# A change to a kernel

A Trainium2 kernel in raw Bass. Each change is traced through the code before it is run; then its result is given, and at the end why.

## The inputs

From the reference program:

~~~python
D_MODEL = 2048
BATCH = 1
SEQ = 256
DEPTH = 2
CHUNK = 64
N_A = max(1, DEPTH // 2)
N_B = DEPTH - N_A
EPS = 1e-6
PLE_DIM = 256
D_FF = 4 * D_MODEL
SSM_EXPAND = 2
D_INNER = SSM_EXPAND * D_MODEL
SSM_HEADDIM = 64
SSM_HEADS = D_INNER // SSM_HEADDIM
SSM_GROUPS = 8
SSM_STATE = 128
CONV_W = 4
GN = SSM_GROUPS * SSM_STATE
CONV_DIM = D_INNER + 2 * GN
IN_PROJ_DIM = D_INNER + CONV_DIM + SSM_HEADS
MLA_HEADS = 16
QK_NOPE = 128
QK_ROPE = 64
QK_HEAD = QK_NOPE + QK_ROPE
V_HEAD = 128
Q_LORA = 512
KV_LORA = 512
ROPE_THETA = 10000.0
Q_BLOCK = 128
kernel_name = 'yoco_mamba2_mla_hybrid'
~~~

The reference program's inputs, by name, type and shape:

~~~text
x: float32 [1, 256, 2048]
p: float32 [2, 1, 256, 256]
positions: int32 [1, 256]
ln_mix: float32 [2, 2048]
ln_mlp: float32 [2, 2048]
mlp_w1: float32 [2, 2048, 8192]
mlp_w2: float32 [2, 8192, 2048]
ple_norm: float32 [2, 2048]
ple_gate_w: float32 [2, 2048, 2048]
ple_proj_w: float32 [2, 256, 2048]
ssm_in_w: float32 [1, 2048, 10304]
ssm_conv_w: float32 [1, 4, 6144]
ssm_conv_b: float32 [1, 6144]
ssm_dt_bias: float32 [1, 64]
ssm_a_log: float32 [1, 64]
ssm_d: float32 [1, 64]
ssm_norm: float32 [1, 4096]
ssm_out_w: float32 [1, 4096, 2048]
kv_in_norm: float32 [2048]
w_dkv: float32 [2048, 512]
ckv_norm: float32 [512]
w_kr: float32 [2048, 64]
w_uk: float32 [512, 2048]
w_uv: float32 [512, 2048]
k_nope_norm: float32 [128]
k_rope_norm: float32 [64]
w_dq: float32 [1, 2048, 512]
cq_norm: float32 [1, 512]
w_uq: float32 [1, 512, 3072]
q_nope_norm: float32 [1, 128]
q_rope_norm: float32 [1, 64]
mla_out_w: float32 [1, 2048, 2048]
~~~

## The kernel

This version passes the check below. Parts that the changes do not touch are left out, as marked.

~~~python
import math
from contextlib import ExitStack
from itertools import chain
import numpy as np
import concourse.bass as bass
from concourse import mybir
F32, F32R, BF16, I32, U16 = mybir.dt.float32, mybir.dt.float32r, mybir.dt.bfloat16, mybir.dt.int32, mybir.dt.uint16
ALU, ACT, AX = mybir.AluOpType, mybir.ActivationFunctionType, mybir.AxisListType
P = 128
TOK, NT = 256, 2
D = 2048
KT = D // P
D_FF = 4 * D
PLE = 256
EPS = 1e-6
D_INNER, HEADS, HDIM, GROUPS, STATE, CONV_W = 2 * D, 64, 64, 8, 128, 4
# ... lines 17 to 22 left out
MH, NOPE, ROPE, VH, LORA = 16, 128, 64, 128, 512
QH = NOPE + ROPE
HALF = ROPE // 2
QUADS, QUAD = 4, 4
THETA = 10000.0
SCALE = float(QH) ** -0.5
NB = D // 512
# ... lines 30 to 45 left out
SEVENS = 2, 5
SEVEN_TICKS = [sum(4 if m in SEVENS else 2 for m in range(n)) for n in range(KT // 2 + 1)]
# ... lines 48 to 55 left out
V_MIX, V_MLP, V_PLE, V_KVIN, V_CKV, V_CQ, V_KN, V_QN = 0, 32, 64, 96, 112, 116, 120, 121
# ... lines 57 to 61 left out
class Walk:
# ... lines 63 to 78 left out
    def skip(self, name, n=1):
        self.k[name] = self.k.get(name, 0) + n
def trunk_kernel(nc, x, p, positions, ln_mix, ln_mlp, mlp_w1, mlp_w2, ple_norm, ple_gate_w, ple_proj_w,
# ... lines 82 to 85 left out
    with ctx:
# ... lines 87 to 91 left out
        h = sb("h", [P, NT, D])
        xa_both = sb("xa", [P, KT, 2, TOK], F32R)
        xa = xa_both[:, :, 0], xa_both[:, :, 1]
        ya = sb("ya_hi", [P, KT, TOK], F32R), sb("ya_lo", [P, KT, TOK], F32R)
        ya_bytes = 4 * KT * TOK
# ... lines 97 to 118 left out
        r_sb, sq_sb, tmp = sb("r_sb", [P, NT, 512]), sb("sq_sb", [P, NT, 512]), sb("tmp", [P, 4, TOK])
# ... lines 120 to 161 left out
        prj = part(NT, D)
# ... lines 163 to 170 left out
        k_t, q_t = (v[:, :, :].rearrange("p t n -> p (t n)").rearrange("p (a b) -> p a b", a=QUAD)
# ... lines 172 to 201 left out
        first_tmp = (tmp[:, :, :], k_t, q_t, tmp[:, :, :])
# ... lines 203 to 205 left out
        S = {n: sem(n) for n in (
# ... lines 207 to 214 left out
            "wd",
# ... lines 216 to 226 left out
            "cf",
# ... lines 228 to 302 left out
        def c512(start):
            return slice(start, start + 512)
# ... lines 305 to 311 left out
        def _(sp):
# ... lines 313 to 318 left out
            def unit(weight, cols, r0=0, jobs=None):
                v = row_tiles(weight)
                for k in range(KT // 2):
                    load(v[:, r0 + 2 * k:r0 + 2 * k + 2, cols])
                    for job in (jobs or {}).get(k, ()):
                        job()
            def rows_of_pair(weight, n, r0=0, jobs=None):
                v = row_tiles(weight)
                tick = 0
                for m in range(KT // 2):
                    for k in range(2):
                        load(v[:, r0 + 2 * m + k, 512 * n:512 * n + 1024].rearrange("p (c n) -> p c n", c=2))
                        for job in (jobs or {}).get(tick, ()):
                            job()
                        tick += 1
                    if m in SEVENS:
                        w.skip("G", 2)
                        tick += 2
# ... lines 337 to 363 left out
            def out_blocks_in(blocks, jobs=None):
                v = row_tiles(out_w)
                for m, (u, _) in enumerate(blocks):
                    g, n = divmod(u, NB)
                    for k in range(2):
                        load(v[:, 4 * g + 2 * k:4 * g + 2 * k + 2, c512(512 * n)])
                        for job in (jobs or {}).get(2 * m + k, ()):
# ... lines 371 to 377 left out
            def first_chunk(k):
                load(first[:, 2 * k:2 * k + 2, c512(COL_B)])
            sp.dma_start(vrows[0:ln_mix.shape[0] * KT, 0], ln_mix.rearrange("l (a b) -> (l a) b", b=P))\
                .then_inc(S["mix"], 16)
            for k in range(KT // 2):
                first_chunk(k)
                if k in (2, 4):
                    blk = k // 2 + 1
                    sp.dma_start(h[:, :, c512(512 * blk)], x_in[:, :, c512(512 * blk)]).then_inc(s_x[blk], 16)
            for n, v in enumerate((ssm_dt_bias[0], ssm_a_log[0], ssm_d[0], q_rope_norm[0], k_rope_norm)):
                sp.dma_start(bc[:, n], v.partition_broadcast(P)).then_inc(S["loads"], 16)
            sp.dma_start(pos_i[:, :], positions[0].rearrange("(t p) -> p t", p=P),
                         allow_slow_non_contiguous=True).then_inc(S["loads"], 16)
            load(row_tiles(in_w)[:, :, COL_DT:COL_DT + HEADS], narrow)
            for n in range(1, 4):
                unit(in_w, c512(COL_B + 512 * n), jobs={3: [turn_rows]} if n > 1 else None)
            unit(in_w, c512(COL_X), jobs={3: [turn_rows]})
            unit(in_w, c512(COL_Z), jobs={3: [turn_rows, conv_rows(0)]})
            unit(in_w, c512(COL_X + GW), jobs={4: [lags], 5: [last_lag]})
            unit(in_w, c512(COL_Z + GW), jobs={3: [conv_rows(1)]})
            for r, blocks in enumerate(OUT_ROUNDS):
                x_cols, z_cols = c512(COL_X + GW * (r + 2)), c512(COL_Z + GW * (r + 2))
                n = 2 * len(blocks)
                out_blocks_in(blocks, {4: [lags]})
                unit(in_w, x_cols, jobs={0: [last_lag] if r == 0 else [lags] if n == 4 else [], 7 - n: [last_lag] if r else []})
                if r < GROUPS - 3:
                    unit(in_w, z_cols, jobs={3: [conv_rows(r + 2)]})
            out_blocks_in(OUT_TAIL[0], {0: [conv_rows(GROUPS - 1)]})
            unit(in_w, c512(COL_Z + GW * (GROUPS - 1)), jobs={0: [lags], 3: [last_lag]})
            for blocks in OUT_TAIL[1:]:
                out_blocks_in(blocks)
            def turn_block():
                n = w.tick("wd")
                words, turned = words_of_two[n % 2], turned_of_two[n % 2]
                sp.wait_ge(S["wd"], n + 1)
                for t in range(NT):
                    sp.dma_start_transpose(turned[:, :, :, t * P:t * P + P].rearrange("p s f n -> p (s f) n"),
                                           words[:, t].rearrange("p s n -> p (s n)")).then_inc(s_turned[n % 2], 16)
            def mlp(layer):
                up, down = mlp_w1[layer], mlp_w2[layer]
                u = row_tiles(up)
                for m, (j, k) in enumerate(UP_FIRST):
                    load(u[:, 2 * k:2 * k + 2, c512(512 * j)])
# ... lines 421 to 433 stand in the diff
                    else:
                        unit(down, c512(2 * 512), q * KT)
                        unit(down, c512(3 * 512), q * KT, {2: [turn_block], 7: [turn_block]})
            def gates(layer):
                v = row_tiles(ple_proj_w[layer])
                for n in range(NB):
                    load(v[:, :, c512(512 * n)])
                g = row_tiles(ple_gate_w[layer])
                for m, (n, k) in enumerate(DOWN_FIRST):
                    load(g[:, 2 * k:2 * k + 2, c512(512 * n)])
                    if m in (1, 9):
                        turn_block()
                unit(ple_gate_w[layer], c512(2 * 512))
                unit(ple_gate_w[layer], c512(3 * 512), 0, {3: [turn_block], 6: [turn_block]} if layer == 0 else None)
            mlp(0)
            gates(0)
            unit(w_dq[0], c512(0), 0, {5: [turn_block]})
            load(row_tiles(w_kr), narrow)
            unit(w_dkv, c512(0))
            uq, uk, uv = row_tiles(w_uq[0]), row_tiles(w_uk), row_tiles(w_uv)
            def q_heads(i):
                for col, cols in ((0, 512), (512, Q2)):
                    for k in range(2):
                        load(uq[:, 2 * k:2 * k + 2, i * (QUAD * QH) + col:i * (QUAD * QH) + col + cols],
                             lambda v, cols=cols: v[:, :, 0:cols])
            def kv_heads(i):
                for v in (uk, uv):
                    for k in range(2):
                        load(v[:, 2 * k:2 * k + 2, c512(i * 512)])
            wo = row_tiles(mla_out_w[0])
            def out_rows(tiles, blocks):
                for n in blocks:
                    for k in tiles:
                        load(wo[:, k:k + 2, c512(512 * n)])
# ... lines 468 to 483 left out
            for n in range(NB - 1):
                sp.wait_ge(S["hadd"], done + n)
                sp.dma_start(o[:, :, c512(512 * n)], h[:, :, c512(512 * n)]).then_inc(S["outd"], 16)
            for n, (t, a, b) in enumerate(LAST_PIECES):
                cols = slice(D - 512 + a, D - 512 + b)
# ... lines 489 to 492 left out
        def _(pool):
# ... lines 494 to 498 left out
            values = (-0.5, EPS, 1.0 / D, 1.0 / LORA, 1.0 / NOPE, 1.0 / ROPE)
# ... lines 500 to 546 left out
            def stream_root(n):
# ... lines 548 to 551 left out
                last = root(rstd[:, n], D, rstd[:, n])
# ... lines 553 to 602 left out
        def _(act):
# ... lines 604 to 624 left out
            def unit(jobs=None, halves=8, cols=512, gains=None):
                before = w.k.get("G", 0)
                for n in range(halves):
                    if gains is None:
                        split(cols)
                    else:
                        split_gained(gains + 2 * n)
                    for job in (jobs or {}).get(n, ()):
                        job(before)
            def split_made(made, cols=1024):
                g = w.tick("G")
                act.wait_ge(S["tc"], w.k["tc"] + made)
# ... lines 637 to 639 left out
            def pair_unit(jobs=None):
                before = w.k["G"]
                def after(tick):
                    for job in (jobs or {}).get(tick, ()):
                        job(before)
                for m in range(KT // 2):
                    tick = SEVEN_TICKS[m]
                    if m in SEVENS:
                        w.skip("tc", 3)
                        w.land(w.k["G"])
                        split_made(-1)
                        after(tick)
                        split()
                        after(tick + 1)
                        split_made(-2)
                        after(tick + 2)
                        split_made(0, 512)
                        after(tick + 3)
                    else:
                        for k in range(2):
                            split()
                            after(tick + k)
            def sums_hi(n):
                def job(before=None):
                    act.wait_ge(S["ss"], w.tick("ss") + 1)
                    act.activation(xs_both[:, n, 0], r_sb[:, 1], ACT.Copy).then_inc(S["xh"], 1)
                return job
            def first_shared(bank):
                def job(before):
                    act.wait_ge(S["used"], before + SEVEN_TICKS[SEVENS[-1]] + 3)
                    act.wait_ge(S["sv"], w.tick("p1"))
                    act.activation(tmp[:, 0:2, :].rearrange("p a n -> p (a n)"), acc[bank][0][:, :], ACT.Copy)\
                        .then_inc(S["p1"], 1)
                return job
# ... lines 674 to 698 left out
            def sums(n, blk, event="hadd"):
                def job(before=None):
                    if event == "hadd":
                        act.wait_ge(S["hadd"], w.at("hadd", w.tick("hadd") + 1))
                    squares(lambda t: h[:, t, c512(512 * blk)], lambda t: ssq[:, n, t, blk:blk + 1], "sums")
# ... lines 704 to 706 left out
            def join_up(before=None):
# ... lines 708 to 713 left out
            def words_of(blk, ahead=1):
                def job(before=None):
                    n = w.tick("wd")
# ... lines 717 to 720 left out
                    for t in range(NT):
                        src = h[:, t, c512(512 * blk)].bitcast(U16).rearrange("p (n s) -> p s n", s=2)
                        last = act.activation(words[:, t], src, ACT.Copy)
                    last.then_inc(S["wd"], 1)
# ... lines 725 to 728 left out
            act.dma_start(h[:, :, c512(512)], x_in[:, :, c512(512)]).then_inc(s_x[1], 16)
# ... lines 730 to 851 left out
                unit({1 if BLOCKS[r] == 2 else 0: [x_silu] if r else [], 3: [decays], 5: [cb_between]})
                unit({3: [y_sums], 4: [rows_out(X_PAIR[r])], 7: [y_hi((r + 1) % 2)]}, halves=8 if r < GROUPS - 3 else 12)
            unit({0: [exponents(0)], 1: [exponents(1)], 3: [x_silu], 4: [decays], 6: [cb_between]})
            unit({2: [gate_z("A")], 3: [y_sums], 7: [y_hi(1)]})
            w.skip("hadd", 4 * (GROUPS - 1))
            unit({7: [sums(1, 0), act_hi(tiles(xa, 0))]})
            def mlp(layer, pp, first):
                n = 1 + 3 * layer
                w.skip("tr", 2 + layer)
                def unzip(j, up_banks, back=0):
                    def job(before):
                        n = w.tick("wd")
                        words = words_of_two[n % 2]
                        act.wait_ge(S["used"], before - back)
                        act.wait_ge(S["jn"], n - 1)
                        for t in range(NT):
                            last = act.activation(words[:, t], halfwords(up_banks[j % 2], t), ACT.Copy)
                        last.then_inc(S["wd"], 1)
                    return job
                def unzip_sums(c):
                    def job(before):
                        n = w.tick("wd")
                        words = words_of_two[n % 2]
                        act.wait_ge(S["cf"], w.tick("cf") + 1)
                        act.wait_ge(S["jn"], n - 1)
                        for t in range(NT):
                            src = shared_sums[t][c].bitcast(U16).rearrange("p (n s) -> p s n", s=2)
                            last = act.activation(words[:, t], src, ACT.Copy)
                        last.then_inc(S["wd"], 1)
                    return job
                def up_hi(j):
                    return act_hi(tiles(ya, j), q_t, "sq")
                one, two = (pp[0], "M"), (pp[1], "T")
                unit(first, halves=16)
# ... lines 886 to 897 stand in the diff
                act.dma_start(p_sb, p[layer, 0].rearrange("(t p) n -> p t n", p=P)).then_inc(S["pin"], 16)
                w.skip("jn", 4 * 4 + 2 + layer)
                w.skip("tr", 2)
                unit({3: [words_of(0), sums(n + 1, 0)], 7: [act_hi(tiles(xa, 0)), words_of(1), sums(n + 1, 1)]})
                unit({1: [act_hi(pt[0][:, :, :], tp[:, 0:2, :], "Tp")],
                      5: [act_hi(tiles(xa, 1)), words_of(2), sums(n + 1, 2)]})
            def gates(layer, pp):
                n = 2 + 3 * layer
                def product(j):
                    return take(lambda t: prj[:, t, c512(512 * j)], (pp[0], "M", pp[1], "M")[j], "pj", late=j + 1)
                def gate(j):
                    take_gate = take(lambda t: r_sb[:, t], pp[j % 2], "gs", ACT.Sigmoid, n)
                    def job(before):
                        if layer and j:
                            act.wait_ge(S["hadd"], w.at("hadd", w.tick("hadd") + 1))
                        take_gate(before)
                    return job
                def own_before(job, back):
                    return lambda before: job(before - back)
                unit({2: [act_hi(tiles(xa, 2))], 3: [product(0)]}, halves=4)
                unit({0: [own_before(product(1), 4)], 1: [own_before(product(2), 4), words_of(3), sums(n, 3)],
                      2: [own_before(product(3), 4)], 6: [act_hi(tiles(xa, 3))]}, halves=16)
                act.wait_ge(S["rs"], n + 1)
                w.skip("tr", 2)
                if layer == 0:
                    w.skip("tr", 3)
                    w.skip("jn", NB)
                    w.skip("Th", NB + 3)
                    unit({1: [own_before(gate(0), 2)], 3: [words_of(0), sums(n + 1, 0)], 4: [gate(1)],
                          6: [words_of(1), sums(n + 1, 1)]})
                    unit({0: [act_hi(tiles(ya, 0), joined, "jn")], 3: [act_hi(tiles(ya, 1), joined, "jn"), gate(2)],
                          5: [words_of(2), sums(n + 1, 2)]})
                    unit({2: [act_hi(tiles(ya, 2), joined, "jn")], 3: [gate(3)],
                          6: [sums(n + 1, 3), act_hi(tiles(ya, 3), tp[:, :, :], "Th")]}, gains=V_MIX + 16)
# ... lines 932 to 939 left out
            mlp(0, "BA", {1: [act_hi(tiles(xa, 1))], 2: [words_of(2, 2)], 4: [words_of(3, 3), sums_hi(2)], 6: [sums(1, 1)],
                          7: [act_hi(tiles(xa, 2))], 8: [sums_hi(3)], 9: [sums(1, 2)], 10: [act_hi(tiles(xa, 3))],
# ... lines 942 to 1000 left out
            def q_copy():
                copied(q_t, vt[:, V_QN:V_QN + 1])
# ... lines 1003 to 1035 left out
            w.skip("ahi", -2)
# ... lines 1037 to 1149 left out
            w.skip("hadd", 2 * NB)
            unit({4: [act_hi(tiles(xa, 0)), sums(4, 0)], 5: [words_of(1, 1)]}, halves=7)
            mlp(1, "AB", {0: [words_of(2, 2)], 3: [act_hi(tiles(xa, 1))], 4: [words_of(3, 3)],
                          5: [sums_hi(2)], 6: [act_hi(tiles(xa, 2))], 7: [sums_hi(3)], 8: [sums(4, 1)],
# ... lines 1154 to 1156 left out
        def _(dve):
# ... lines 1158 to 1188 left out
            def unit(jobs=None, halves=8, cols=512, gains=None):
                before = w.k.get("G", 0)
                for n in range(halves):
                    if gains is None:
                        rest(cols)
                    else:
                        rest_gained(gains + 2 * n)
                    for job in (jobs or {}).get(n, ()):
                        job(before)
# ... lines 1198 to 1206 left out
            def pair_unit(jobs=None):
                before = w.k["G"]
                made = [before + SEVEN_TICKS[m] for m in SEVENS]
                def first_differences(g):
                    for n in (g, g + 1):
                        dve.wait_ge(s_raw[n % RAW], w.lands(n))
                    a, b, into = g % RAW, (g + 1) % RAW, raw[:, (g + 2) % RAW]
                    if a < b:
                        last = dve.tensor_tensor(into, raw[:, a:b + 1, 1], raw[:, a], ALU.subtract)
                    else:
                        dve.tensor_tensor(into[:, 0], raw[:, a, 1], raw[:, a, 0], ALU.subtract)
                        last = dve.tensor_tensor(into[:, 1], raw[:, b, 1], raw[:, a, 1], ALU.subtract)
                    signal(last, "tc")
                def second_sums(g):
                    a, b, made_first = raw[:, g % RAW], raw[:, (g + 1) % RAW], raw[:, (g + 2) % RAW]
                    dve.wait_ge(S["tc"], w.k["tc"])
                    signal(dve.tensor_tensor(a[:, 1], a[:, 0], made_first[:, 1], ALU.add), "tc")
                    dve.wait_ge(S["tc"], w.k["tc"])
                    signal(dve.tensor_tensor(raw[:, (g + 3) % RAW, 0], b[:, 0], a[:, 1], ALU.subtract), "tc")
                def after(tick):
                    for g in made:
                        if before + tick == g - 2:
                            first_differences(g)
                        elif before + tick == g - 1:
                            second_sums(g)
                    for job in (jobs or {}).get(tick, ()):
                        job(before)
                for m in range(KT // 2):
                    tick = SEVEN_TICKS[m]
                    if m in SEVENS:
                        for k in range(2):
                            w.land(w.k["G"])
                            rest_made()
                            after(tick + k)
                        rest_made()
                        after(tick + 2)
                        rest_made(P)
                        after(tick + 3)
                    else:
                        for k in range(2):
                            rest()
                            after(tick + k)
            def x_sums_of_seven(n, first):
                def job(before=None):
                    a = [[first[:, k, t * P:t * P + P] for k in range(2)] for t in range(NT)]
                    s1, s2, s3, s4 = (r_sb[:, 1, k * P:k * P + P] for k in range(4))
                    dve.tensor_tensor(s3, a[0][0], a[1][0], ALU.subtract)
                    own(dve.tensor_tensor(s1, a[1][0], a[1][1], ALU.add))
                    own(dve.tensor_tensor(s2, s1, a[0][0], ALU.subtract))
                    dve.tensor_tensor(s4, a[0][1], s2, ALU.subtract).then_inc(S["ss"], 1)
                return job
            def sums_lo(n):
                def job(before=None):
                    dve.wait_ge(S["xh"], w.tick("xh") + 1)
                    dve.tensor_tensor(xs_both[:, n, 1], r_sb[:, 1], xs_both[:, n, 0].bitcast(F32), ALU.subtract)\
                        .then_inc(S["xs"], 1)
                return job
# ... lines 1264 to 1290 left out
            def add_scaled(pair, blk, layer):
                def job(before):
                    dve.wait_ge(S["used"], w.at("G", before))
                    for t in range(NT):
                        v = h[:, t, c512(512 * blk)]
# ... lines 1296 to 1299 left out
            def add(pair, blk, late=0):
                def job(before):
                    dve.wait_ge(S["used"], w.at("G", before + late))
                    for t in range(NT):
                        v = h[:, t, c512(512 * blk)]
# ... lines 1305 to 1310 left out
            def other_rows(before):
                on("Tv")
                for n, cols in enumerate(V_ROWS):
                    skip = V_MLP if n == 0 else 0
                    last = dve.tensor_copy(vt[:, P * n + skip:P * n + cols], rows_psum[:, P * n + skip:P * n + cols])
# ... lines 1316 to 1490 left out
            for n in range(3):
                jobs = {0: [join_rows], 3: [conv_taps(taps_of[n], (1,))], 4: [conv_taps(taps_of[n], (2,))],
                        5: [conv_taps(taps_of[n], (3,))]}
                if n == 0:
                    jobs[2] = [dt_sums]
                unit(jobs)
            w.skip("xr", 4)
            w.skip("si", 4)
# ... lines 1499 to 1527 left out
            def mlp(layer, pp, first):
                def gained(j):
                    return gain(V_PLE + 16 * layer + 4 * j, "jn", joined)
                def square(before):
# ... lines 1532 to 1534 left out
                    signal(dve.scalar_tensor_tensor(q_t, joined, 0.0, joined, ALU.max, ALU.mult), "sq")
                def up_lo(j):
                    return lo(tiles(ya, j), q_t)
                def down(n, pair):
# ... lines 1539 to 1542 left out
                one, two = shared_rows
                def up_shared(banks):
                    (_, p6), (p5, p7) = (acc[b] for b in banks)
                    (first, right), (below, last) = shared_sums
                    def start(before):
                        on("p1")
                        own(dve.tensor_tensor(right, p6[:, :], first, ALU.add))
                        own(dve.tensor_tensor(below, p7[:, :], right, ALU.add))
                    def end(before):
                        dve.tensor_tensor(right, p5[:, :], right, ALU.add)
                        signal(dve.tensor_tensor(last, p5[:, :], below, ALU.add), "sv")
                    return start, end
                def up_all(c, pair):
                    def job(before):
                        dve.wait_ge(S["used"], before)
                        dve.wait_ge(S["sv"], w.now("sv"))
                        for t in range(NT):
                            v = shared_sums[t][c]
                            done = dve.tensor_tensor(v, acc[pair][t][:, :], v, ALU.add)
                        done.then_inc(S["cf"], 1)
                    return job
                def add_shared(n, banks):
                    (p1, p6), (p5, p7) = (acc[b] for b in banks)
                    cut = [[h[:, t, c512(512 * (n + c))] for c in range(2)] for t in range(NT)]
                    def into(v, src, t):
                        return dve.scalar_tensor_tensor(v, src, rstd_sq[:, layer, t:t + 1], v, ALU.mult, ALU.add)
                    def start(before):
                        on("p1")
                        own(dve.tensor_tensor(one, p6[:, :], one, ALU.add))
                        into(cut[0][0], p1[:, :], 0)
                        own(dve.tensor_tensor(two, p7[:, :], one, ALU.add))
                    def end(before):
                        own(dve.tensor_tensor(one, p5[:, :], one, ALU.add))
                        into(cut[1][0], two, 1)
                        own(into(cut[0][1], one, 0))
                        own(dve.tensor_tensor(two, p5[:, :], two, ALU.add))
                        signal(into(cut[1][1], two, 1), "sv")
                    return start, end
                a, b = (pp[0], "M"), (pp[1], "T")
                unit(first, halves=16)
                for q in range(4):
# ... lines 1584 to 1599 stand in the diff
                qq = pp[1], pp[0]
                unit({2: [down(0, a[0])], 3: [down(1, a[1])], 6: [join, gained(0)]})
                unit({0: [lo(tiles(xa, 0))], 1: [lo((pt[0][:, :, :], pt[1][:, :, :]), tp[:, 0:2, :])],
                      3: [down(2, qq[0])], 4: [join, gained(1)], 6: [lo(tiles(xa, 1))]})
            def gates(layer, pp):
                def gated(j):
                    def job(before):
                        on("gs")
                        if j == 0:
                            dve.wait_ge(S["pj"], 4 * layer + 4)
                        own(dve.tensor_tensor(r_sb[:, :, :], r_sb[:, :, :], prj[:, :, c512(512 * j)], ALU.mult))
                        v = h[:, :, c512(512 * j)]
                        signal(dve.tensor_tensor(v, v, r_sb[:, :, :], ALU.add), "hadd")
                    return job
                unit({1: [join, gain(V_PLE + 16 * layer + 8, "jn", joined)], 2: [lo(tiles(xa, 2))],
                      3: [add_scaled(pp[1], 3, layer)]}, halves=4)
                unit({5: [join, gain(V_PLE + 16 * layer + 12, "jn", joined)], 7: [lo(tiles(xa, 3))]}, halves=16)
                if layer == 0:
                    w.skip("Th", 1)
                    unit({1: [gated(0)], 4: [gated(1)], 7: [join]})
                    unit({1: [lo(tiles(ya, 0), joined)], 2: [join], 3: [gated(2)], 4: [lo(tiles(ya, 1), joined)]})
                    unit({1: [join], 3: [lo(tiles(ya, 2), joined), gated(3)], 7: [lo(tiles(ya, 3), tp[:, :, :])]},
                         gains=V_MIX + 16)
                else:
                    unit({1: [gated(0)], 4: [gated(1)]})
                    unit({3: [gated(2)]})
                    for t, a, b in LAST_PIECES:
                        on("gs")
                        cols = slice(D - 512 + a, D - 512 + b)
                        own(dve.tensor_tensor(r_sb[:, t, a:b], r_sb[:, t, a:b], prj[:, t, cols], ALU.mult))
                        signal(dve.tensor_tensor(h[:, t, cols], h[:, t, cols], r_sb[:, t, a:b], ALU.add), "hadd")
            add_out = lambda n: before_out(add("BA"[n % 2], n, 2 * n + 2))
            in_gain = lambda col: gain(V_MLP + col, "jn", joined)
            mlp(0, "BA", {0: [lo(tiles(xa, 0))], 1: [gain(V_MLP + 4), add_out(2)], 2: [lo(tiles(xa, 1))],
                          3: [add_out(3), x_sums_of_seven(2, tmp[:, 0:2])], 5: [sums_lo(2)], 6: [join, in_gain(8)],
                          8: [lo(tiles(xa, 2)), x_sums_of_seven(3, tmp[:, 2:4])], 9: [sums_lo(3), join, in_gain(12)],
# ... lines 1636 to 1644 left out
            def gained_kr(before):
# ... lines 1646 to 1648 left out
                dve.tensor_tensor(v, v, vt[:, V_KVIN:V_KVIN + KT].unsqueeze(2).to_broadcast([P, KT, ROPE]),
# ... lines 1650 to 1719 left out
            def key_rope(before=None):
                own(normalised(kr_tm, 10, 2))
                own(dve.tensor_tensor(kr_tm, kr_tm, bc[:, 4].unsqueeze(1).to_broadcast([P, NT, ROPE]), ALU.mult))
                two = lambda v: (v[:, :, 0:HALF], v[:, :, HALF:ROPE])
                pad_a, pad_b = prob[0][:, 0:NT * HALF], prob[0][:, NT * HALF:2 * NT * HALF]
                pad_a, pad_b = (v.rearrange("p (a b) -> p a b", a=NT) for v in (pad_a, pad_b))
                rotate(two(krp[:, 1]), two(kr_tm), cos[:, :, :], sin[:, :, :], pad_a, pad_b).then_inc(S["kv0"], 1)
# ... lines 1727 to 1846 left out
            mlp(1, "AB", {2: [lambda before: add("B", 3, 0)(before), join, in_gain(20)], 4: [lo(tiles(xa, 1)), x_sums_of_seven(2, tmp[:, 0:2])],
                          5: [sums_lo(2), join, in_gain(24)], 7: [lo(tiles(xa, 2)), x_sums_of_seven(3, tmp[:, 2:4])],
                          8: [sums_lo(3), join, in_gain(28)], 10: [lo(tiles(xa, 3))]})
            gates(1, "BA")
        @block.tensor
        def _(pe):
            w = Walk(pe)
            def hold(banks, event):
                for b in banks:
# ... lines 1856 to 1859 left out
                for b in banks:
# ... lines 1861 to 1886 left out
            def pair_unit(x, sums, banks, shared, event, ready, need=None):
                hold(banks, event)
                w.tick(event)
                w.busy[banks[1]] = event, w.k[event]
                (p1, p6), (p5, p7) = (acc[b] for b in shared)
                def x_part(tile, t):
                    return x[0][:, tile, t * P:t * P + P], x[1][:, tile, t * P:t * P + P]
                for m in range(KT // 2):
                    if need and m % 2 == 0:
                        pe.wait_ge(S["act"], need[m // 2])
                    if m in SEVENS:
                        n = SEVENS.index(m)
                        first, last = n == 0, n == len(SEVENS) - 1
                        s1, s2, s3, s4 = ([xs_both[:, sums + n, part, k * P:k * P + P] for part in range(2)] for k in range(4))
                        pe.wait_ge(S["xs"], ready + n)
                        if first:
                            hold(shared, "sv")
                        g = w.tick("G")
                        pe.wait_ge(S["lo"], g + 1)
                        three(p1[:, :], *x_part(2 * m, 0), g, 0, first, last)
                        three(p6[:, :], *s2, g, 1, first, last).then_inc(S["used"], 1)
                        g = w.tick("G")
                        pe.wait_ge(S["lo"], g + 1)
                        three(acc[banks[0]][0][:, :], *x_part(2 * m + 1, 0), g, 0, False, False)
                        three(acc[banks[1]][0][:, :], *s4, g, 1, False, False).then_inc(S["used"], 1)
                        g = w.tick("G")
                        pe.wait_ge(S["lo"], g + 1)
                        three(p5[:, :], *s1, g, 0, first, last)
                        three(p7[:, :], *s3, g, 1, first, last).then_inc(S["used"], 1)
                        g = w.tick("G")
                        pe.wait_ge(S["lo"], g + 1)
                        three(acc[banks[0]][1][:, :], *x_part(2 * m + 1, 1), g, 0, False, False).then_inc(S["used"], 1)
                    else:
                        for k in range(2):
                            g = w.tick("G")
                            pe.wait_ge(S["lo"], g + 1)
                            for c in range(2):
                                for t in range(NT):
                                    mm = three(acc[banks[c]][t][:, :], *x_part(2 * m + k, t), g, c,
                                               m + k == 0, m + k == KT // 2)
                            mm.then_inc(S["used"], 1)
            def narrow_chunk(x, dst):
# ... lines 1929 to 1931 left out
                for k in range(KT):
                    both = parts[:, k].rearrange("p s n -> p (s n)")
                    pe.matmul(dst, both, x[0][:, k], start=k == 0, stop=False)
                    mm = pe.matmul(dst, both, x[1][:, k], start=False, stop=k == KT - 1)
# ... lines 1936 to 1943 left out
            def unit(x, pair, event, jobs=None, need=None):
                hold(pair, event)
                for n in range(8):
                    if need and n % 2 == 0:
                        pe.wait_ge(S["act"], w.at("act", need[n // 2]))
                    chunk(x, 2 * n, pair, n == 0, n == 7)
                    for job in (jobs or {}).get(n, ()):
                        job()
# ... lines 1952 to 1979 left out
            def turn_first_x(m):
                pe.wait_ge(s_x0[m], 16)
                w.skip("act")
                flip(lambda j, t: h[:, t, TOK * m + P * j:TOK * m + P * j + P],
                     lambda j, t: first_psum[0][m][:, j, t * P:t * P + P], 2, NT).then_inc(S["Th"], 1)
            def turn_x(blk):
                pe.wait_ge(s_x[blk], 16)
                w.skip("act")
# ... lines 1988 to 1990 left out
            def turn_last_x():
                pe.wait_ge(S["tm"], 2)
                turn_x(NB - 1)
                w.skip("tm", NB + 1)
# ... lines 1995 to 2029 left out
            w.skip("nt")
# ... lines 2031 to 2054 left out
                    for n in range(GH):
                        last = pe.matmul(mid[b][:, HDIM * n:HDIM * n + HDIM], dec[b][:, n], xdt[:, b, n],
                                         start=True, stop=True)
                last.then_inc(S["Ty"], 1)
            def turn_y():
                on("yn")
                hold("T", "act")
                flip(lambda j, t: sq_sb[:, t, P * j:P * j + P], feature, 4, NT).then_inc(S["Tyt"], 1)
            def out_piece(blocks, jobs):
                for m, (u, pair) in enumerate(blocks):
                    g, n = divmod(u, NB)
                    if n == 0:
                        pe.wait_ge(S["act"], NB + 2 + g)
                    hold(pair, "hadd")
                    for k in range(2):
                        chunk(ya, 4 * (g % 2) + 2 * k, pair, k == 0, k == 1)
                        for job in jobs.get(2 * m + k, ()):
                            job()
            pe.wait_ge(S["setup"], 2)
            pe.wait_ge(S["vt"], 2)
            for n, job in enumerate((lambda: turn_narrow(dt_t, "dt_x"), cumulative, turn_cumulative)):
                unit(xa, "AB"[n % 2], "xr", {0: [job]})
            unit(xa, "B", "xr")
            unit(xa, "A", "sz")
            unit(xa, "B", "xr", {4: [c_b]})
            unit(xa, "A", "sz", {0: [y_products], 5: [turn_y]})
            for r, blocks in enumerate(OUT_ROUNDS):
                out_piece(blocks, {4: [c_b]})
                unit(xa, X_PAIR[r], "xr", {0: [c_b] if len(blocks) == 2 else [], 6: [y_products]})
                if r < GROUPS - 3:
                    unit(xa, Z_PAIR[r], "sz", {4: [turn_y]})
            out_piece(OUT_TAIL[0], {4: [turn_y], 10: [c_b]})
            unit(xa, "A", "sz", {6: [y_products]})
            out_piece(OUT_TAIL[1], {4: [turn_y]})
            out_piece(OUT_TAIL[2], {3: [turn_h(0, 29)], 6: [turn_h(1, 30)]})
# ... lines 2090 to 2097 stand in the diff
                    flip(lambda j, t: p_sb[:, t, P * j:P * j + P], feature, 2, NT).then_inc(S["Tp"], 1)
                base = 32 + 32 * layer + 12
                w.skip("act", 2 + layer)
                w.skip("tm", 2 + layer)
                w.skip("wd", 2 + layer)
                need = needs(4)
                pairs = pp[0], "M"
                for pair in pairs:
                    hold(pair, "wd")
                for j, k in UP_FIRST:
                    if j == 0 and k % 2 == 0:
                        pe.wait_ge(S["act"], need[k // 2])
                    chunk(xa, 2 * k, pairs[j], k == 0, k == 7)
                one, two = (pp[0], "M"), (pp[1], "T")
                made = 10 * layer + 1
# ... lines 2113 to 2124 stand in the diff
                pp = pp[1] + pp[0]
                c = w.k["act"]
                w.skip("act")
                unit(ya, pp[0], "hadd", {5: [turn_p]})
                unit(ya, pp[1], "hadd")
                w.skip("act", 2)
                w.skip("tm", 4)
                w.skip("wd", 4)
                pe.wait_ge(S["act"], c + 2)
                for n, pair in enumerate((pp[0], "M", pp[1], "M")):
                    hold(pair, "pj")
                    chunk(pt, 0, pair, True, True)
                w.skip("act")
                need = c + 1, c + 3, c + 4, c + 5
                for pair in pp:
                    hold(pair, "gs")
                for n, k in DOWN_FIRST:
                    if n == 0 and k % 2 == 0:
                        pe.wait_ge(S["act"], need[k // 2])
                    chunk(xa, 2 * k, pp[n], k == 0, k == 7)
                for n in range(1 + (layer == 0)):
                    unit(xa, pp[n], "gs")
                if layer == 0:
                    w.skip("act", 3)
                    w.skip("wd", 3)
                if layer:
                    hold(pp[1], "gs")
                    for n in range(6):
                        chunk(xa, 2 * n, pp[1], n == 0, False)
                    g = w.k["G"]
                    pe.wait_ge(S["lo"], g + 2)
                    for t, a, b in LAST_PIECES:
                        rows, dst = slice(t * P, t * P + P), acc[pp[1]][t][:, a:b]
                        for k in range(4):
                            xh, xl = xa[0][:, 12 + k, rows], xa[1][:, 12 + k, rows]
# ... lines 2160 to 2165 left out
                w.skip("hadd", NB)
# ... lines 2167 to 2176 left out
            def turn_c(n):
                def job():
                    src = (r_sb, sq_sb)[n]
                    pe.wait_ge(S["cn"], 2 * n + 1)
                    if n:
                        w.skip("act")
# ... lines 2183 to 2230 left out
            def scores(i, j):
# ... lines 2232 to 2238 left out
                for t, (a, b) in enumerate(((0, P), (P, 3 * P))):
                    rows = slice(t * P, t * P + P)
                    pe.matmul(m[:, a:b], q_t[:, j, rows], k_t[:, j, 0:b - a], start=t == 0, stop=False)
# ... lines 2242 to 2314 left out
def kernel(**inputs):
# ... lines 2316 to 2323 left out
    out = nc.dram_tensor("out_0", (1, TOK, D), F32, kind="ExternalOutput").ap()
# ... lines 2325 to 2327 left out
~~~

## The check

Each version is built for the chip and then run in the instruction-level simulator with its race detector on. The run must end, and the outputs must be finite and agree with the reference within bounds. A version can fail by a data race, a semaphore race, a deadlock, NaN or inf, wrong values, a read of memory that it has not written, or a refusal by the build. The simulator fills memory that was never written with NaN and refuses most reads of bytes that still belong to an earlier tile. The race detector takes semaphore waits and drains, with what follows from them, as order. Queue order serves between TensorE's matmuls and transposes, except in the row-tile case below; on another engine it does not order a compute instruction's write after an earlier compute instruction's read, whatever the distance. It also counts as data races, when nothing orders them, two engines on one PSUM bank and 32-partition quadrant, reads included; two matmuls from different row tiles of one tiling mode into one bank and quadrant; and two Pool instructions in which different Q7 cores both read or both write the same 16 partitions, the cores being counted from each operand's start partition. A wait on an engine's compute instruction covers its earlier compute instructions. Most reads of SBUF or PSUM bytes last written under another tensor's name are refused, padding included.

## Change 1, to the kernel above

~~~diff
--- before.py
+++ after.py
@@ -421,13 +421,8 @@
                     if m in UP_TURNS[layer]:
                         turn_block()
                 for q in range(4):
-                    if q:
-                        unit(up, c512(q * D + 2 * 512), jobs={6: [turn_block], 7: [turn_block]})
-                        unit(up, c512(q * D + 3 * 512), jobs={6: [turn_block]})
-                    else:
-                        unit(up, c512(2 * 512))
-                        unit(up, c512(3 * 512), jobs={1: [turn_block], 3: [turn_block]})
-                    rows_of_pair(down, 0, q * KT, {3: [] if q else [turn_block], 11: [turn_block]})
+                    rows_of_pair(up, 4 * q + 2, 0, {11: [turn_block], 13: [turn_block]})
+                    rows_of_pair(down, 0, q * KT, {11: [turn_block], 13: [turn_block]})
                     if q < 3:
                         rows_of_pair(down, 2, q * KT)
                         rows_of_pair(up, 4 * q + 4)
@@ -886,12 +881,11 @@
                 for q in range(4):
                     if q:
                         pair_unit({18: [first_shared(two[0])]})
-                        unit({3: [unzip_sums(0)], 4: [unzip_sums(1)], 6: [join_up], 7: [up_hi(0)]})
-                    else:
-                        unit({1: [unzip(0, one, 2)], 3: [unzip(1, one)], 5: [join_up], 6: [up_hi(0)]})
-                    unit({1 if q else 0: [join_up], 2: [up_hi(1)], 3: [unzip(2, two)], 5: [sums_hi(0)], 7: [join_up]})
-                    pair_unit({1: [up_hi(2)], 3: [unzip(3, two)], 4: [sums_hi(1)], 8: [join_up], 9: [up_hi(3)],
-                               18: [first_shared(two[0])]})
+                    left, right = (unzip_sums(0), unzip_sums(1)) if q else (unzip(0, one), unzip(1, one))
+                    pair_unit({3: [left], 4: [right], 8: [join_up], 9: [up_hi(0)], 15: [join_up], 16: [up_hi(1)],
+                               17: [sums_hi(0)], 18: [first_shared(one[0])]})
+                    pair_unit({3: [unzip_sums(0)], 4: [unzip_sums(1)], 8: [join_up], 9: [up_hi(2), sums_hi(1)],
+                               13: [join_up], 14: [up_hi(3)], 18: [first_shared(two[0])]})
                     if q < 3:
                         pair_unit({18: [first_shared(one[0])]})
                 w.skip("hadd", 3 * NB)
@@ -1584,16 +1578,16 @@
                     if q:
                         shared = up_shared(b)
                         pair_unit({3: [down(2, b[0]), down(3, b[1])], 18: [shared[0]], 19: [shared[1]]})
-                        unit({3: [up_all(0, a[0]), up_all(1, a[1])], 6: [square], 7: [up_lo(0)]})
-                        unit({1: [square], 3: [up_lo(1)], 4: [x_sums_of_seven(0, q_t[:, 0:2])], 6: [sums_lo(0)],
-                              7: [square]})
-                    else:
-                        unit({5: [square], 7: [up_lo(0)]})
-                        unit({0: [square], 3: [up_lo(1), x_sums_of_seven(0, q_t[:, 0:2])], 5: [sums_lo(0)], 7: [square]})
+                    shared = up_shared(a)
+                    pair_unit({3: [up_all(0, a[0]), up_all(1, a[1])] if q else [], 8: [square], 9: [up_lo(0)],
+                               16: [square], 17: [up_lo(1), x_sums_of_seven(0, q_t[:, 0:2])],
+                               18: [shared[0]], 19: [shared[1]]})
+                    if q == 0:
                         dve.wait_ge(S["rs"], 3 * layer + 2)
                     shared = add_shared(0, b)
-                    pair_unit({1: [up_lo(2), x_sums_of_seven(1, q_t[:, 2:4])], 5: [sums_lo(1)], 8: [square],
-                               10: [up_lo(3)], 18: [shared[0]], 19: [shared[1]]})
+                    pair_unit({0: [sums_lo(0)], 3: [up_all(0, b[0]), up_all(1, b[1])],
+                               8: [square, x_sums_of_seven(1, q_t[:, 2:4])], 10: [up_lo(2), sums_lo(1)],
+                               13: [square], 15: [up_lo(3)], 18: [shared[0]], 19: [shared[1]]})
                     if q < 3:
                         shared = add_shared(2, a)
                         pair_unit({3: [down(0, a[0]), down(1, a[1])], 18: [shared[0]], 19: [shared[1]]})
@@ -2090,8 +2084,6 @@
             def needs(posted):
                 return [w.k["act"] - posted + 1 + n for n in range(4)]
             def mlp(layer, pp):
-                def up(j, banks):
-                    unit(xa, banks[j % 2], "wd")
                 def turn_p():
                     pe.wait_ge(S["pin"], 16 * (layer + 1))
                     hold("T", "act")
@@ -2113,12 +2105,11 @@
                 for q in range(4):
                     if q:
                         pair_unit(xa, 2, one, two, "cf", made)
-                        w.skip("wd", 2)
-                    for j in range(2, 4):
-                        up(j, two)
+                    pair_unit(xa, 2, two, one, "cf", made)
                     done = w.k["act"]
                     w.skip("act", 4)
                     ready = made + 2 + 2 * q
+                    w.skip("wd", 4 if q else 2)
                     pair_unit(ya, 0, one, two, "hadd", ready, [done + 1 + n for n in range(4)])
                     if q < 3:
                         pair_unit(ya, 0, two, one, "hadd", ready)
~~~

### Trace

1. The hunks in order.
 - SP: the `unit(up, ...)` pairs become `rows_of_pair(up, 4 * q + 2, ...)`. Turn jobs sit at ticks 11 and 13 of it, and at 11 and 13 of the down pair. This touches the raw ring, `wd` and `s_turned`.
 - ACT: two `unit`s become one `pair_unit`. New jobs are `first_shared(one[0])` and `unzip_sums` in the down pair. This touches `tmp`, `ya`, `xs_both`, `wd`, `cf`, `p1` and `jn`.
 - DVE: `up_shared(a)` is added, along with `up_all(.., b[..])` in the down pair. `sums_lo(0)` moves to tick 0 of the down pair. This touches `shared_sums`, `r_sb[:, 1]`, `q_t`, `cf` and `sv`.
 - PE: `up` is removed and `pair_unit(xa, 2, two, one, "cf", made)` is added, with the `wd` skip moved.

2. Tick grid. `SEVEN_TICKS` is 0, 2, 4, 8, 10, 12, 16, 18, 20. ACT, DVE and PE take 20 ticks each. SP loads 16 and skips 2 for m = 2 and 2 for m = 5, which is also 20. SP jobs at 11 (second load of m = 4) and 13 (second load of m = 5) both run; 14 and 15 never would. `512 * (4q + 2)` equals the old `q * D + 2 * 512`, and 1024 columns cover both old blocks.

3. Turn counts per q. SP makes 2 + 2 = 4. ACT makes `left`, `right` and two `unzip_sums` = 4, and calls `join_up` at 8, 15, 8, 13 = 4. DVE squares at 8, 16, 8, 13 = 4. PE gets 2 `wd` from `UP_FIRST` and skips 2 at q = 0, then skips 4 later; the total is 16. The unchanged `w.skip("jn", 4 * 4 + 2 + layer)` agrees.

4. `cf` counts. PE's `pair_unit` takes two per xa pair: q = 0 has one such pair (2), later q have two (4). DVE: `up_all` for a only `if q`, for b always, giving 2 and 4. ACT: `left, right` are plain `unzip` at q = 0, giving 2 and 4. The order, a's sums and then b's, is the same on all three.

5. `sv` and `p1`. Each xa or ya pair has one `first_shared`, one start and one end. The new pair has `first_shared(one[0])` on ACT, `up_shared(a)` on DVE and shared `one` on PE. `act.wait_ge(S["sv"], w.tick("p1"))` then asks that all earlier shared pairs have ended, which holds without a cycle.

6. Does PE hang on `hold(shared, "sv")` at tick 4 of the q = 0 up pair? Banks `one` were last held with `wd`, so PE needs both unzips. ACT does them after ticks 3 and 4, and they ask `used >= before`, which PE met at the end of `UP_FIRST`. ACT's tick 4 is `split_made(-1)`, needing the sum that DVE makes after tick 3. No link leads back to PE's tick 4. For q > 0 the hold needs `up_all` at DVE tick 3, asking `used >= before` and DVE's own earlier `sv`. In the down pair the shared banks are `two`, released by `up_all(.., b)` at tick 3. Free.

7. Does a turn starve the ring? ACT stops at tick 8 in `join_up` until SP's turn after load 11. That load needs a slot at most 11 − RAW old; `(g + 3) % RAW` beside g makes RAW at least 4, so tick 7 or earlier, already split. DVE's `first_differences(before + 12)` after tick 10 waits on loads 12 and 13. SP reaches them once `wd` from ACT tick 3 is in. The join at ACT tick 13 needs SP's turn directly after load 13, and ACT has already split 13. The join at 15 is easier still. No cycle.

8. `unzip_sums` in the down pair at ticks 3 and 4 waits `jn >= n - 1`. The joins of the up pair were at ticks 8 and 15, earlier on ACT. The words buffer is free.

9. x sums. `SEVENS` m = 2 means ya tiles 4 and 5, which are `q_t[:, 0:2]` of block 1: `square` at 16, `x_sums_of_seven(0, ...)` at 17. m = 5 means tiles 10 and 11, `q_t[:, 2:4]` of block 2: `square` and the sums both at tick 8. `sums_hi(0)` at ACT 17 waits `ss`, and `sums_lo(0)` at DVE tick 0 waits `xh`. PE waits `ready = made + 2 + 2q` at tick 4 and the next value at tick 12, where `sums_lo(1)` came at DVE tick 10. Ten xs per layer match `10 * layer + 1`.

10. Is `r_sb[:, 1]` rewritten at tick 8 while `sums_lo(0)` still reads it? Between them `second_sums` waits `tc` on a DVE instruction issued after `sums_lo(0)`, which covers the read. ACT's read of it was already waited for through `xh`. The same `tc` wait covers `q_t` between `x_sums_of_seven(0)` and the `square` at tick 8.

11. `ya` readiness. PE needs block 2 at tick 10 and block 3 at tick 16; `up_lo(2)` is at DVE tick 10 and `up_lo(3)` at 15. PE's wait does not block DVE from finishing its tick 10. Blocks 0 and 1 finish in the up pair at ticks 9 and 17. Overwriting `ya` for the next q comes a whole pair after its last reader, with `used` waits in `first_shared` between.

12. PSUM reads. `first_shared` waits `used >= before + 15`, so p1, p6, p5 and p7 are all closed. DVE then reads after `on("p1")`. PE's next pair holds `one` until `sv`. At layer end no `up_all` is outstanding.

13. Is `shared_sums` still whole at DVE tick 3 of the down pair? It lives from up-pair tick 18. `tmp[:, 0:2]` is its first tile and nothing but `up_all(0, b[0])` at tick 3 itself writes it until `first_shared` at down-pair 18. ACT's earlier read was followed by a join of the DMA'd words, which orders the rewrite. No join or square falls between 18 and 4. `r_sb[:, 1]`, however, is live from 17 to tick 0 of the next pair, across the writes of `right`, `below` and `last`. The definition of `shared_sums` is left out, so an overlap there can be neither shown nor excluded.

14. `dve.wait_ge(S["rs"], 3 * layer + 2)` now follows the up pair and still precedes the first `rstd_sq` read in `add_shared(0, b)`. `up_shared` reads no rstd. `up` on PE has no caller left in the printed lines.

15. Weighing. No printed line gives a fault; every count balances and every wait has an earlier producer. The riskiest new access is `shared[0]` and `shared[1]` at ticks 18 and 19 beside the pending `r_sb[:, 1]`; it closes only if `shared_sums` lies elsewhere. Otherwise finite wrong values or a race with `sums_lo(0)` would follow. For the banks, the closing line is `act.wait_ge(S["used"], before + SEVEN_TICKS[SEVENS[-1]] + 3)`. The forecast is a pass.

Verdict before the run: it passes the check (chance of passing: 71 in 100).

### Result

The version failed with a data race.

~~~text
RaceCondition: Single-core race (core 0)
READ(sq_sb) without proper synchronization with prior op WRITE(sq_sb) which is DVE instruction #727, but this READ is only synchronized with DVE instructions through #722.
Prior Instruction I-8178 : DVE TensorScalarPtr wait:S[act]>=19 out=[dt.float32@sq_sb_set:[[1024, 128], [1, 1024]]] in=[dt.float32@scratch_set+8192:[[9216, 128], [1, 1024]], 0, dt.float32@scratch_set+8192:[[9216, 128], [1, 1024]]] op0=AluOpType.max reverse0=False op1=AluOpType.mult reverse1=False apply_transpose=False is_tensor_scalar_addr=False is_scalar_tensor_tensor=True is_tensor_tensor_scan=False negate_second_output=False  update:S[sq]++1
Current Instruction I-8179 : DVE TensorTensor out=[dt.float32@r_sb_set+768:[[1024, 128], [1, 128]]] in=[dt.float32@sq_sb_set+512:[[1024, 128], [1, 128]], dt.float32@sq_sb_set+640:[[1024, 128], [1, 128]]] op=AluOpType.subtract 
~~~

## Trying a fix

The write #727 is `square` at tick 8 of the down pair: S[sq] is raised and `q_t`, 1024 columns of `sq_sb`, is its output. The refused reader subtracts `sq_sb` columns 512 and 640 into `r_sb` column 768, the `s3` line of `x_sums_of_seven(1, q_t[:, 2:4])`. The change put both into one list, `8: [square, x_sums_of_seven(1, ...)]`, with no wait between; queue order does not serve on DVE, and the reader is covered only through #722. Before, `up_lo(2)` stood between: likely it waits for `up_hi(2)`, which waits for `sq`. A repair must restore that link. Moving the sums behind `up_lo(2)` at tick 10 reuses it, but `sums_hi(1)` on ACT must then move from 9 to 10, or ACT would wait before the split DVE needs. The other sums, at tick 17, already follow `up_lo(1)`.

~~~diff
--- before.py
+++ after.py
@@ -885,5 +885,5 @@
                     pair_unit({3: [left], 4: [right], 8: [join_up], 9: [up_hi(0)], 15: [join_up], 16: [up_hi(1)],
                                17: [sums_hi(0)], 18: [first_shared(one[0])]})
-                    pair_unit({3: [unzip_sums(0)], 4: [unzip_sums(1)], 8: [join_up], 9: [up_hi(2), sums_hi(1)],
+                    pair_unit({3: [unzip_sums(0)], 4: [unzip_sums(1)], 8: [join_up], 9: [up_hi(2)], 10: [sums_hi(1)],
                                13: [join_up], 14: [up_hi(3)], 18: [first_shared(two[0])]})
                     if q < 3:
@@ -1587,5 +1587,5 @@
                     shared = add_shared(0, b)
                     pair_unit({0: [sums_lo(0)], 3: [up_all(0, b[0]), up_all(1, b[1])],
-                               8: [square, x_sums_of_seven(1, q_t[:, 2:4])], 10: [up_lo(2), sums_lo(1)],
+                               8: [square], 10: [up_lo(2), x_sums_of_seven(1, q_t[:, 2:4]), sums_lo(1)],
                                13: [square], 15: [up_lo(3)], 18: [shared[0]], 19: [shared[1]]})
                     if q < 3:
~~~

`up_lo(2)` now brings the order after `square`, as in the passing kernel. The counts of `ss`, `xh` and `xs` stay. ACT splits tick 10 before it waits for `ss`, and DVE issues the sums before it waits for `xh`, so no cycle forms; PE wants the result only at tick 12. The wait on `xh` also orders these reads before the `square` at 13. What remains is a later fault in the left-out lines, chiefly where `shared_sums` lies. Chance of passing: 77 in 100.

The patched version passed the check.

The pass confirms that the race was the missing order before the sums' read, and that the new ticks bring no deadlock; the patched version was not run on a chip. The patch cures the fault. The link through `up_lo(2)` was not the only repair: any wait that covers `square` before the sums would do. The sums now run two ticks later, and DVE waits at tick 10 for ACT's `sums_hi(1)` directly after the sums. That `up_lo(2)` carries the order through ACT is a guess at left-out bodies, marked "likely"; the result fits it.

## Why change 1 failed

The deciding rule is from the race detector's terms: a read after a write on VectorE needs a wait or an explicit drain, queue order not sufficing; the Trainium skill's VectorE page agrees that the DRAIN after each op does not make it safe. Before the change the `up_lo` in front of each `x_sums_of_seven` on `q_t`, or a job of that kind in an earlier tick, stood between `square` and the read.

The chip is unclear (not run). For a streamed read like this one, the page measured stale data in the writer's last ≈32 bf16 columns (it also measured stale `[P,1]` scalar operands), with one intervening op removing it. `s3` reads elements 512 to 767, and the tail is first read by `s1`, after `s3`.

The trace in hindsight. Step 9 went wrong. It says "`square` and the sums both at tick 8" and passes straight on to the waits on `ss` and `xh` and the `xs` count. It did not ask what orders `square`'s output before the next DVE instruction. Step 10 looked at `q_t` only for the write after the earlier read, never for this read after write.

The printed code shows the gap: `x_sums_of_seven` opens with a bare `tensor_tensor`, and `square` ends in `signal(..., "sq")`. The contrast was in the same hunk: the old pair had `1: [up_lo(2), x_sums_of_seven(1, q_t[:, 2:4])]`, and the new up pair has `17: [up_lo(1), x_sums_of_seven(0, q_t[:, 0:2])]`.

The `r_sb[:, 1]` risk named in steps 13 and 15 did not show as a fault: the patched version keeps the same ticks 17, 18, 19 and 0, and it passes. Step 15's "No printed line gives a fault" is false, since the two adjacent jobs and the calls in them are printed. Its claim that every wait has an earlier producer did not ask whether every read has a wait.

To carry over. When jobs on VectorE are moved and one reads what another wrote, at any distance, check that a semaphore wait or a drain between them covers the write. A job such as `up_lo` that used to stand between may have been the only thing carrying it.
